# A change to a kernel

A Trainium2 kernel in raw Bass. Each change is traced through the code before it is run; then its result is given, and at the end why.

## The inputs

From the reference program:

~~~python
D_MODEL = 1024
BATCH = 1
SEQ = 256
DEPTH = 2
CTX_LEN = 256
GRID_W = 64
N_MIXERS = 2
EXPAND = 2
D_INNER = EXPAND * D_MODEL
MLSTM_HEADS = 4
MLSTM_HEAD_DIM = D_INNER // MLSTM_HEADS
CHUNK = 64
CONV_K = 3
FOURIER_GROUPS = 8
FOURIER_GROUP_DIM = D_INNER // FOURIER_GROUPS
N_MLSTM_LAYERS = (DEPTH + 1) // 2
N_FOURIER_LAYERS = DEPTH // 2
LAST_MLSTM = ((DEPTH - 1) // N_MIXERS) * N_MIXERS
EPS = 1e-6
H = MLSTM_HEADS
DH = MLSTM_HEAD_DIM
N_EVEN = (DEPTH + 1) // 2
N_ODD = DEPTH // 2
D_A = D_MODEL // 2
A_CONV = 3
D_B = D_MODEL // 2
POOL_WINDOWS = (2, 4, 8, 16)
POOL_GROUPS = len(POOL_WINDOWS)
POOL_GC = D_B // POOL_GROUPS
EV_IN = 3 * D_A + D_B
EV_MIX = D_A + D_B
D_C = D_MODEL // 2
HEAD_DIM = 64
H_C = D_C // HEAD_DIM
Q_BLOCK = 128
D_D = D_MODEL // 2
D_CONV = 31
OD_IN = 3 * D_C + H_C + 2 * D_D
OD_MIX = D_C + D_D
D_FF = int(math.ceil((8 * D_MODEL / 3) / 256) * 256)
ALPHA = (2.0 * DEPTH) ** 0.25
BETA = (8.0 * DEPTH) ** -0.25
LN_EPS = 1e-5
def setup_inputs(seed=0):
    out = dict(first_inputs(seed))
    for name, value in second_inputs(seed + 1).items():
        if name != "x":
            out[name + "_2"] = value
    return out
def setup_inputs(seed=0):
    import zlib
    import numpy as np
    out = dict(_drawn_inputs(seed))
    spreads = {}
    factors = {'m_conv_b': 2.893,
     'm_b_i': 21.848,
     'od_forget_b_2': 39.488,
     'od_dw_b_2': 8.0,
     'od_cn_g_2': 6.015,
     'od_cn_b_2': 21.749}
    for name, (base, spread) in spreads.items():
        noise = np.random.default_rng([zlib.crc32(name.encode()), seed]).standard_normal(out[name].shape)
        drawn = base * np.exp(spread * noise) if base else spread * noise
        out[name] = __import__('jax').numpy.asarray(drawn.astype(out[name].dtype))
    for name, factor in factors.items():
        out[name] = (out[name] * factor).astype(out[name].dtype)
    return out
~~~

## The kernel

This version passes the check below. Parts that the changes do not touch are left out, as marked.

~~~python
from contextlib import ExitStack
import numpy as np
import concourse.bass as bass
from concourse import mybir
F32 = mybir.dt.float32
F32R = mybir.dt.float32r
ALU = mybir.AluOpType
ACT = mybir.ActivationFunctionType
AX = mybir.AxisListType
P = 128
D = 1024
KD = D // P
SEQ = 256
CTX = 256
TOK = CTX + SEQ
E = 2048
KE = E // P
HEADS = 4
DH = E // HEADS
HC = DH // P
# ... lines 21 to 25 left out
KF = FF // P
HALF = 512
KH = HALF // P
FH = 8
FD = 64
TAPS = 31
# ... lines 32 to 36 left out
RING = 2
DFT_H = GD // 2 + 1
DFT_C = 2 * DFT_H
UNROLL = 4
SLOT = 2048
N_ADA0, N_XM, N_QK, N_OZ, N_ADA1, N_MOUT = 8, 8, 8, 16, 16, 8
N_FIN, N_FOUT, N_EVIN, N_EVOUT = 16, 8, 8, 4
N_FFI, N_FFO, N_ODIN, N_ODOUT = KF, KF // 2, 10, 4
STARTS = {}
# ... lines 46 to 51 left out
    STARTS[_name] = _at
    _at += _n
SLOTS = _at
# ... lines 55 to 82 left out
def since(kind, name):
    total = 0
    for other, (n, centred, split, keep) in NORMS.items():
        if other == name:
            return total
        total += {"mean": centred, "centred": centred * n, "var": 1, "root": 1, "hi": split * n,
                  "split": split * n, "out": keep * n}.get(kind, n)
class Chain:
    def __init__(self, eng, sem):
        self.eng, self.sem, self.base, self.n = eng, sem, 0, 0
    def step(self, ins):
        ins.then_inc(self.sem, 1)
        self.n += 1
    def join(self, back=0):
        self.eng.wait_ge(self.sem, self.base + self.n - back)
    def enter(self, i, per):
        self.start, self.per = self.n, per
        self.base, self.n = i * per + self.start, 0
    def leave(self, rounds):
        assert self.n == self.per, (self.n, self.per)
        self.base, self.n = 0, self.start + rounds * self.per
def program(nc, w_in, x_in, ctx_in, vec_in, vec2_in, cst_in, dft_in, fsel_in, row_in, out):
    with ExitStack() as ctx:
        sems = {}
        def S(name):
            if name not in sems:
                sems[name] = ctx.enter_context(nc.semaphore(name))
            return sems[name]
# ... lines 111 to 113 left out
        ring = sb("ring", (P, RING, SLOT))
# ... lines 115 to 119 left out
        rows = sb("rows", (FH, 8))
        ones_d = sb("ones_d", (P, P))
        ones_h = sb("ones_h", (P, P))
# ... lines 123 to 125 left out
        eps = sb("eps", (P, 2))
        rstd = sb("rstd", (P, TOK))
# ... lines 128 to 173 left out
        g_hi = sc("g_hi", (P, KF, SEQ), F32R)
        g_lo = sc("g_lo", (P, KF, SEQ), F32R)
        sq = sc("sq", (P, KD, SEQ))
        gate = sc("gate", (P, 2, SEQ))
        gated = sc("gated", (P, 4, SEQ))
        vec2 = sc("vec2", (P, VECS2))
        pad_a = sc("pad_a", (P, KH, 32 + SEQ))
# ... lines 181 to 193 left out
        acc31 = sc("acc31", (P, KH, SEQ))
        logit = sc("logit", (P, FH, 2, SEQ))
        probT = sc("probT", (P, 2, 2, SEQ))
        vtok = sc("vtok", (P, 2, HALF))
        frow = sc("frow", (FH, 5, SEQ))
        fsel = sc("fsel", (FH, FH, P))
        stat = sc("stat", (P, 3, 2 * FH))
        second.close()
        ps = ctx.enter_context(nc.psum_tensor("ps", [P, 8, 512], F32))
        def vcol(name, k=0, n=1):
            if name in VEC:
                return vec[:, bass.ds(VEC[name][0] + k, n)]
            return vec2[:, bass.ds(VEC2[name][0] + k, n)]
        def cc(name, a=0, b=None):
            o, n = CST[name]
            return cst[:, o + a:o + (n if b is None else b)]
        ident = cc("ident")
        gate_w = vcol("gate_w", 0, 48 * 16).rearrange("p (c g) -> p c g", g=16)
        forget_w = vcol("forget_w", 0, KD * FH).rearrange("p (k f) -> p k f", f=FH)
        pool_w = vcol("pool_w", 0, KH * P).rearrange("p (g d) -> p g d", d=P)
        wide_tiles = [w[:, :, :].rearrange("p s (k n) -> p s k n", k=8) for w in (w_hi, w_lo)]
        head_tiles = [w[:, :, :].rearrange("p s (k n) -> p s k n", k=4) for w in (w_hi, w_lo)]
        deep_tiles = [w[:, :, :].rearrange("p s (k n) -> p s k n", k=2) for w in (w_hi, w_lo)]
        acc = ps[:, 4:8, :].rearrange("p b n -> p (b n)").rearrange("p (m t) -> p m t", t=SEQ)
        mean_ps = ps[:, 0, 0:SEQ]
        var_ps = ps[:, 1, 0:SEQ]
        def wide(a, n):
            return a.rearrange("p (o t) -> p o t", o=1).to_broadcast([P, n, a.shape[1]])
        loaded = [S(f"weights_loaded_{s}") for s in range(RING)]
        block = ctx.enter_context(nc.Block())
        @block.sync
# ... lines 225 to 238 stand in the diff
                sp.dma_start(out[:, k], X[:, k, :]).then_inc(S("result_stored"), 16)
            sp.wait_ge(S("result_stored"), 32)
        @block.tensor
        def _(pe):
            mm = nc.tensor.matmul
            def slot(q0, body, t, u, i=0):
                for half in range(2):
                    pe.wait_ge(S("lo_ready"), i * (2 * UNROLL) + (2 * (q0 + u) + half + 1))
                    body(t, u % 4, (q0 + u) % 2, half)\
                        .then_inc(S("slot_done") if half else S("half_used"), 1)
            def walk(n, q0, body):
                for t in range(min(n, UNROLL)):
                    slot(q0, body, t, t)
                at = UNROLL
                if n // UNROLL > 2:
                    with pe.Fori(1, n // UNROLL) as i:
                        for u in range(UNROLL):
                            slot(q0, body, i * UNROLL + u, u, i)
                    at = n // UNROLL * UNROLL
                for t in range(at, n):
                    slot(q0, body, t, t)
            def triple(dst, w, x, start, stop):
                (w_h, w_l), (x_h, x_l) = w, x
                mm(dst, w_h, x_h, start=start, stop=False, skip_group_check=True)
                mm(dst, w_h, x_l, start=False, stop=False, skip_group_check=True)
                return mm(dst, w_l, x_h, start=False, stop=stop, skip_group_check=True)
            def project(n, name, x, moved, norm=None, before=0, last_slot=None):
                def body(t, u, s, half):
                    if half == 0 and (not isinstance(t, int) or t >= 4):
                        pe.wait_ge(moved, t + (before - 3))
                    if half == 0 and last_slot is not None and t == n - 1:
                        last_slot()
                    for k in range(4 * half, 4 * half + 4):
                        if norm is not None and isinstance(t, int) and t == 0:
                            pe.wait_ge(S("norm_split"), since("split", norm) + k + 1)
                        for b in range(2):
                            last = triple(ps[:, u, b * SEQ:(b + 1) * SEQ],
                                          [w[:, s, k, b * P:(b + 1) * P] for w in wide_tiles],
                                          [a[:, k, :] for a in x], k == 0 and b == 0, k == KD - 1)
                    return last
                walk(n, STARTS[name], body)
            def summing(x, wait, slots):
                def body(t, u, s, half):
                    wait(t * 2 + half, t)
                    for m in range(KD):
                        last = triple(acc[:, m, :], [w[:, s, half, m * P:(m + 1) * P] for w in deep_tiles],
                                      [a[:, t * 2 + half, :] for a in x],
                                      isinstance(t, int) and t == 0 and half == 0 and m % 2 == 0, half == 1)
                        if t == slots - 1 and half == 1 and m in (1, 3, 5):
                            last.then_inc(S("bank_summed"), 1)
                    return last
                return body
            def accumulate(n, name, x, wait):
                walk(n, STARTS[name], summing(x, wait, n))
            def column_sum(dst, weight, src, n, ready, done, before=0):
                for k in range(n):
                    if ready is not None:
                        pe.wait_ge(ready, before + k + 1)
                    last = mm(dst, weight, src(k), start=(k == 0), stop=(k == n - 1))
                last.then_inc(done, 1)
            pe.wait_ge(S("silc_split"), 1)
            def ada_rows(q, bank):
                def body(t, u, s, half):
                    for k in range(4 * half, 4 * half + 4):
                        for w in wide_tiles:
                            last = mm(ps[0:4, bank, u * SEQ:(u + 1) * SEQ], silc_parts[:, k, :], w[:, s, k, :],
                                      start=(k == 0 and w is wide_tiles[0]),
                                      stop=(k == KD - 1 and w is wide_tiles[1]), skip_group_check=True)
                    return last
                for u in range(2):
                    slot(q, body, u, u)
            def ada_turn(pair, bank, col):
                pe.wait_ge(S("ada_moved"), pair + 1)
# ... lines 312 to 315 left out
            for pair in range(N_ADA0 // 2):
                if pair >= 2:
                    pe.wait_ge(S("ada_moved"), pair - 1)
# ... lines 319 to 328 left out
            def xm_slot(t, u, i):
                for half in range(2):
                    pe.wait_ge(S("lo_ready"), i * 4 + (2 * (STARTS["xm"] + u) + half + 1))
# ... lines 332 to 348 left out
            for hd in range(HEADS):
                for part in range(2):
                    for half in range(2):
                        pe.wait_ge(S("lo_ready"), 2 * (STARTS["qk"] + 2 * hd + part) + half + 1)
# ... lines 353 to 436 left out
            def out_slots(a, z):
                body = summing((y_hi, y_lo), lambda c, t: pe.wait_ge(S("y_ready"), c // HC + 1), N_MOUT)
# ... lines 439 to 450 left out
            for n in range(HEADS):
# ... lines 452 to 454 left out
                pair = N_ADA0 // 2 + 2 * n
# ... lines 456 to 515 left out
            accumulate(N_FOUT, "fout", (g_hi, g_lo), lambda c, t: pe.wait_ge(S("fy_split"), c // 2 + 1))
# ... lines 517 to 524 left out
            accumulate(N_EVOUT, "evout", (g_hi, g_lo), lambda c, t: pe.wait_ge(S("evmix_split"), max(c + 1, KH)))
# ... lines 526 to 532 left out
            def forget():
                pe.wait_ge(S("norm_out"), since("out", "ffn0") + KD)
                for k in range(KD):
                    last = mm(ps[0:FH, 4, 0:SEQ], forget_w[:, k, :], X[:, k, :], start=(k == 0),
                              stop=(k == KD - 1))
                last.then_inc(S("forget_done"), 1)
            def odd_in(t, u, s, half):
                if half == 0 and t >= 4:
                    pe.wait_ge(S("odin_moved"), t - 3)
                if half == 0 and t == 3:
                    forget()
                for k in range(4 * half, 4 * half + 4):
                    if t == 0:
                        pe.wait_ge(S("norm_split"), since("split", "ffn0") + k + 1)
                    for b in range(2):
                        w = [a[:, s, k, b * P:(b + 1) * P] for a in wide_tiles]
                        x = [a[:, k, :] for a in (x_hi, x_lo)]
                        if t >= 8:
                            w, x = [a[:, k, b * P:(b + 1) * P] for a in (x_hi, x_lo)], \
                                [a[:, s, k, :] for a in wide_tiles]
                        last = triple(ps[:, u, b * SEQ:(b + 1) * SEQ], w, x, k == 0 and b == 0, k == KD - 1)
                return last
            walk(N_ODIN, STARTS["odin"], odd_in)
            pe.wait_ge(S("cum_ready"), 1)
# ... lines 557 to 569 stand in the diff
                    mm(ps[:, (hd + 2) % 4, t * SEQ:t * SEQ + n], U[lo:lo + FD, hd // 2, t * P:(t + 1) * P],
                       U[lo:lo + FD, KH + hd // 2, 0:n], start=True, stop=False)
# ... lines 572 to 584 stand in the diff
                    pe.wait_ge(S("probT_moved"), hd - 1)
                b = hd % 2
                nc.tensor.transpose(ps[:, b, 0:P], logit[:, hd, 0, 0:P], ident)
                nc.tensor.transpose(ps[:, b, P:2 * P], logit[:, hd, 1, 0:P], ident)
# ... lines 589 to 594 stand in the diff
                    turn(hd + 1)
# ... lines 596 to 608 stand in the diff
        def _(act):
            do = nc.scalar.activation
            chain = Chain(act, S("act_order"))
            def hi(q, i=0, per=0):
                if isinstance(q, int) and q >= SLOTS:
                    return
                act.wait_ge(loaded[q % RING], i * (16 * per // RING) + (q // RING + 1) * 16)
                for half in range(2):
                    if q >= 2:
                        act.wait_ge(S("slot_done" if half else "half_used"), i * per + (q - 1))
                    part = slice(half * SLOT // 2, (half + 1) * SLOT // 2)
                    do(w_hi[:, q % 2, part], ring[:, q % RING, part], ACT.Copy).then_inc(S("hi_ready"), 1)
            def load_root():
                chain.join()
                chain.step(do(warm[:, :], eps[:, 0:1], ACT.Sqrt))
            def units(n, name, body=None):
                q0 = STARTS[name]
                def unit(t, u, i=0):
                    if body is None and isinstance(t, int) and t == n - 1:
                        load_root()
                    hi(q0 + u + 2, i, UNROLL)
# ... lines 630 to 633 left out
                at = UNROLL
                if n // UNROLL > 2:
# ... lines 636 to 638 left out
                    at = (n // UNROLL - 1) * UNROLL
# ... lines 640 to 647 left out
            do(silc_parts[:, :, 0:2], silc[:, :, :], ACT.Copy).then_inc(S("silc_rounded"), 1)
# ... lines 649 to 655 left out
            act.dma_start(rows[:, :], row_in).then_inc(S("rows_ready"), 16)
            hi(2)
            act.wait_ge(S("ctx_ready"), 16)
            for k in range(KD):
                do(V[:, k, 0:CTX], xconv[:, k, 0:CTX], ACT.Square).then_inc(S("squares_0"), 1)
# ... lines 661 to 663 left out
            do(rstd[:, :], ps[:, 6, :], ACT.Sqrt, bias=eps[:, 0:1]).then_inc(S("root_0"), 1)
            hi(N_ADA0 - 2)
            hi(N_ADA0 - 1)
            for k in range(KD):
                if k in (0, 3):
                    hi(STARTS["xm"] + k // 3)
                for t, col, dst in ((0, 1, hc), (1, 0, hl)):
                    act.wait_ge(S("scaled_0"), 2 * k + t + 1)
                    do(dst[:, 0, k, :], V[:, k, t * CTX:t * CTX + SEQ], ACT.Identity,
                       bias=modl[:, k, col:col + 1]).then_inc(S("h_rounded"), 1)
# ... lines 674 to 678 left out
            def silu(i, u):
                for b in range(2):
                    act.wait_ge(S("conv_done"), i * 4 + (2 * u + b + 1))
                    a = xconv[:, i * 4 + (2 * u + b), :]
                    do(a, a, ACT.Silu).then_inc(S("xconv_ready"), 1)
# ... lines 684 to 691 left out
            def round_head(hd):
                if hd:
                    act.wait_ge(S("slot_done"), STARTS["qk"] + 2 * hd)
                for k in range(HC):
                    act.wait_ge(S("xconv_ready"), HC * hd + k + 1)
                    do(xsplit[:, 0, k, :], xconv[:, HC * hd + k, :], ACT.Copy).then_inc(S("xc_rounded"), 1)
# ... lines 698 to 755 left out
            def weigh(hd):
# ... lines 757 to 765 left out
                for d, t, lo, hi in ((0, 0, 0, SEQ), (0, 1, 0, SEQ), (0, 2, P, SEQ),
                                     (1, 0, 0, SEQ), (1, 1, 0, SEQ), (1, 3, 0, P)):
                    chain.step(do(w[:, d, t, lo:hi], ps[:, 0, d * SEQ + lo:d * SEQ + hi], ACT.Exp,
                                  bias=gcol[:, d, t, hd:hd + 1]))
# ... lines 770 to 778 left out
            def move_values(hd):
# ... lines 780 to 782 left out
                at = 4 if hd < HEADS - 1 else 0
                do(work(2 * (hd % 2)), ps[:, at:at + 2, :].rearrange("p b (c j) -> p (b c) j", c=2), ACT.Copy)\
                    .then_inc(S("heads_moved"), 1)
            def squares(hd):
# ... lines 787 to 790 left out
            def root(hd):
# ... lines 792 to 823 left out
            def norm(name, bias, n=KD, src=X, centred=True, split=True, keep=True):
                for k in range(n):
                    kind = "centred" if centred else "in"
                    act.wait_ge(S(f"norm_{kind}"), since(kind, name) + k + 1)
                    do(sq[:, k, :], src[:, k, :], ACT.Square).then_inc(S("norm_squares"), 1)
                act.wait_ge(S("norm_var"), since("var", name) + 1)
                e = 1 if centred else 0
                do(rstd[:, 0:SEQ], var_ps, ACT.Sqrt, bias=eps[:, e:e + 1]).then_inc(S("norm_root"), 1)
                def shift(dst, k, done):
                    act.wait_ge(S("norm_scaled"), since("scaled", name) + k + 1)
                    if bias is None:
                        do(dst[:, k, :], sq[:, k, :], ACT.Copy).then_inc(done, 1)
                    else:
                        do(dst[:, k, :], sq[:, k, :], ACT.Identity, bias=bias(k)).then_inc(done, 1)
# ... lines 838 to 857 left out
            for t in range(N_FIN):
                hi(STARTS["fin"] + t + 2)
                move_fin(t, t % 4)
                if t == 9:
                    act.wait_ge(S("dft_ready"), 16)
                    do(dft_parts[0], dft[:, :, :], ACT.Copy).then_inc(S("dft_rounded"), 1)
            for g in range(GROUPS):
                if g >= 2:
                    act.wait_ge(S("f_done"), g - 1)
                for n in range(2):
                    act.wait_ge(S("pq_done"), 2 * g + n + 1)
                    do(pq[0][:, g % 2, n, :], ps[:, 2 * (g % 2) + n, 0:DFT_C], ACT.Copy).then_inc(S("pq_rounded"), 1)
# ... lines 870 to 884 left out
            def feed_forward(l):
                def gating(t, u):
# ... lines 887 to 889 left out
                    do(gate[:, u % 2, :], ps[:, u, 0:SEQ], ACT.Silu).then_inc(S("gate_ready"), 1)
                units(N_FFI, f"ffi{l}", gating)
                units(N_FFO, f"ffo{l}")
                norm(f"ffn{l}", lambda k: vcol(f"ffn_b{l}", k), split=l == 0)
            feed_forward(0)
            def move_odin(t, u):
                act.wait_ge(S("slot_done"), STARTS["odin"] + t + 1)
                if t < 4:
                    if t >= 2:
                        act.wait_ge(S("odin_moved"), t - 1)
                    do(gate[:, t % 2, :], ps[:, t, SEQ:2 * SEQ], ACT.Sigmoid).then_inc(S("glu_ready"), 1)
                    return
                if t == 4:
                    act.wait_ge(S("odin_moved"), 4)
                if t < 8:
                    dst = U[:, 2 * (t - 4):2 * (t - 4) + 2, :]
                else:
                    dst = vtok[:, :, (t - 8) * SEQ:(t - 7) * SEQ]
                do(dst, ps[:, u, :].rearrange("p (b j) -> p b j", b=2), ACT.Copy)\
                    .then_inc(S("odin_moved"), 1)
            for t in range(N_ODIN):
                hi(STARTS["odin"] + t + 2)
# ... lines 912 to 923 stand in the diff
                    last = do(a, a, ACT.Exp, scale=FD ** -0.5, bias=stat[:, 1, 2 * hd + t:2 * hd + t + 1],
                              accum_out=stat[:, 2, 2 * hd + t:2 * hd + t + 1])
# ... lines 926 to 940 stand in the diff
                    act.wait_ge(S("attn_done"), hd - 1)
# ... lines 942 to 947 stand in the diff
            norm("mix1", lambda k: vcol("mix_b1", k))
            feed_forward(1)
        @block.gpsimd
        def _(pool):
            pair_op = nc.gpsimd.tensor_tensor
            def lo(q):
                for half in range(2):
                    pool.wait_ge(S("hi_ready"), 2 * q + half + 1)
                    part = slice(half * SLOT // 2, (half + 1) * SLOT // 2)
                    pair_op(w_lo[:, q % 2, part], ring[:, q % RING, part], w_hi[:, q % 2, part],
                        ALU.subtract).then_inc(S("lo_ready"), 1)
            pool.wait_ge(S("lo_ready"), 2 * STARTS["xm"])
            for q in range(STARTS["xm"], STARTS["qk"] + 2):
                lo(q)
            pool.wait_ge(S("slot_done"), STARTS["oz"])
            pool.wait_ge(S("vec_ready"), 16)
            for c in range(KE):
                a = xconv[:, c, CTX:TOK]
                nc.gpsimd.tensor_scalar(a, a, vcol("skip", c), None, ALU.mult).then_inc(S("skip_ready"), 1)
# ... lines 967 to 971 left out
            for t in range(N_OZ // 2):
# ... lines 973 to 976 left out
                for a in (o_sb[:, c, :], xconv[:, c, CTX:TOK]):
                    pair_op(a, a, z_sb[:, c, :], ALU.mult).then_inc(S("z_applied"), 1)
# ... lines 979 to 982 left out
            def rest_of_y(hd):
                pool.wait_ge(S("y_rounded"), hd + 1)
                c = slice(HC * hd, HC * hd + HC)
                pair_op(y_lo[:, c, :], work(2 * (hd % 2)), y_hi[:, c, :], ALU.subtract).then_inc(S("y_ready"), 1)
            pool.wait_ge(S("lo_ready"), 2 * (STARTS["ada1"] + 2))
# ... lines 988 to 994 left out
            for g in range(GROUPS):
                pool.wait_ge(S("fy_rounded"), g + 1)
                c = slice(2 * g, 2 * g + 2)
                pair_op(g_lo[:, c, :], zf[:, c, :], g_hi[:, c, :], ALU.subtract).then_inc(S("fy_split"), 1)
            pool.wait_ge(S("norm_in"), since("in", "rmsf") + KD)
            for a in (pad_a, pad_b, pad_c, pad_d):
                nc.gpsimd.memset(a[:, :, 0:32], 0.0).then_inc(S("pads_clear"), 1)
            for c in range(2 * KH):
                pool.wait_ge(S("evmix_rounded"), c + 1)
                src = U[:, 3 * KH + c if c < KH else c - KH, :]
                pair_op(g_lo[:, c, :], src, g_hi[:, c, :], ALU.subtract).then_inc(S("evmix_split"), 1)
            def feed_forward(l):
                def rest(t, u):
                    pool.wait_ge(S("ffi_rounded"), t + (N_FFI * l + 1))
                    pair_op(g_lo[:, t, :], gated[:, u, :], g_hi[:, t, :], ALU.subtract).then_inc(S("ffi_split"), 1)
                for t in range(4):
                    rest(t, t)
                with pool.Fori(1, N_FFI // 4) as i:
                    for u in range(4):
                        rest(i * 4 + u, u)
                for t in range(N_FFI // 4 * 4, N_FFI):
                    rest(t, t % 4)
# ... lines 1017 to 1029 stand in the diff
            v = nc.vector
            chain = Chain(dve, S("dve_order"))
            def lo(q, i=0, per=0, halves=(0, 1)):
                if isinstance(q, int) and q >= SLOTS:
                    return
                for half in halves:
                    dve.wait_ge(S("hi_ready"), i * (2 * per) + (2 * q + half + 1))
                    part = slice(half * SLOT // 2, (half + 1) * SLOT // 2)
                    v.tensor_tensor(w_lo[:, q % 2, part], ring[:, q % RING, part], w_hi[:, q % 2, part],
                                    ALU.subtract).then_inc(S("lo_ready"), 1)
            def units(n, name, body=None):
                q0 = STARTS[name]
                for t in range(min(n, UNROLL)):
                    lo(q0 + t + 2, halves=() if body is None and t == n - 1 else (0, 1))
                    if body is not None:
                        body(t, t)
                at = UNROLL
                if n // UNROLL > 2:
                    with dve.Fori(1, n // UNROLL - 1) as i:
                        for u in range(UNROLL):
                            lo(q0 + u + 2, i, UNROLL)
                            if body is not None:
                                body(i * UNROLL + u, u)
                    at = (n // UNROLL - 1) * UNROLL
# ... lines 1054 to 1060 left out
            v.memset(ones_h[:, :], 1.0 / HALF).then_inc(S("ones_ready"), 1)
# ... lines 1062 to 1068 left out
            for pair in range(N_ADA0 // 2):
# ... lines 1070 to 1075 left out
                dve.wait_ge(S("slot_done"), 2 * pair + 2)
                if pair >= 2:
                    dve.wait_ge(S("ada_turned"), pair - 1)
                v.tensor_copy(arow[:, pair % 2, :], ps[0:4, 2 + pair % 2, :]).then_inc(S("ada_moved"), 1)
# ... lines 1080 to 1088 left out
            v.scalar_tensor_tensor(scl[:, KD:2 * KD], modl[:, KD:2 * KD, 0], 1.0, vcol("norm_g0", 0, KD),
                                   ALU.add, ALU.mult).then_inc(S("mod0_ready"), 1)
# ... lines 1091 to 1100 left out
            for k in range(KD):
                v.scalar_tensor_tensor(V[:, k, 0:CTX], xconv[:, k, 0:CTX], scl[:, k:k + 1], rstd[:, 0:CTX],
                                       ALU.mult, ALU.mult).then_inc(S("scaled_0"), 1)
                v.scalar_tensor_tensor(V[:, k, CTX:TOK], X[:, k, :], scl[:, KD + k:KD + k + 1],
                                       rstd[:, CTX:TOK], ALU.mult, ALU.mult).then_inc(S("scaled_0"), 1)
# ... lines 1106 to 1134 left out
            def split_head(hd):
                for k in range(HC):
                    dve.wait_ge(S("xc_rounded"), HC * hd + k + 1)
                    v.tensor_tensor(xsplit[:, 1, k, :], xconv[:, HC * hd + k, :], xsplit[:, 0, k, :],
                                    ALU.subtract).then_inc(S("xc_split"), 1)
# ... lines 1140 to 1338 left out
            norm("rms1", lambda k: scl[:, 2 * KD + k:2 * KD + k + 1], False,
                 bias=lambda k: modl[:, 3 * KD + k, 0:1], late=STARTS["fin"] + 1)
# ... lines 1341 to 1351 left out
            def rest_of_pq(g):
                for n in range(2):
                    dve.wait_ge(S("pq_rounded"), 2 * g + n + 1)
                    v.tensor_tensor(pq[1][:, g % 2, n, :], ps[:, 2 * (g % 2) + n, 0:DFT_C], pq[0][:, g % 2, n, :],
                                    ALU.subtract).then_inc(S("pq_moved"), 1)
            rest_of_pq(0)
            for g in range(GROUPS):
# ... lines 1359 to 1365 left out
                v.tensor_copy(g_hi[:, 2 * g:2 * g + 2, :], a).then_inc(S("fy_rounded"), 1)
# ... lines 1367 to 1394 left out
            def taps():
                chain.join()
                for t in range(KH):
                    chain.step(v.tensor_scalar(U[:, t, :], pad_d[:, t, 30:30 + SEQ], vcol("ev_conv", 3 * t), None,
                                               ALU.mult))
                for k in (1, 2):
                    for t in range(KH):
                        chain.join(KH - 1)
                        chain.step(v.scalar_tensor_tensor(U[:, t, :], pad_d[:, t, 30 + k:30 + k + SEQ],
                                                          vcol("ev_conv", 3 * t + k), U[:, t, :],
                                                          ALU.mult, ALU.add))
            def pool_out():
                dve.wait_ge(S("pool_done"), 1)
                for g in range(KH):
# ... lines 1409 to 1412 left out
                    v.tensor_copy(g_hi[:, g, :], U[:, 3 * KH + g, :]).then_inc(S("evmix_rounded"), 1)
# ... lines 1414 to 1438 left out
            for t in range(KH):
                chain.join(KH - 1 - t)
                v.tensor_copy(g_hi[:, KH + t, :], U[:, t, :]).then_inc(S("evmix_rounded"), 1)
# ... lines 1442 to 1445 left out
            def feed_forward(l):
                def gating(t, u):
# ... lines 1448 to 1450 left out
                    v.tensor_tensor(gated[:, u, :], gate[:, u % 2, :], ps[:, u, SEQ:2 * SEQ], ALU.mult)\
                        .then_inc(S("ffi_moved"), 1)
                    dve.wait_ge(S("ffi_moved"), t + (N_FFI * l + 1))
                    v.tensor_copy(g_hi[:, t, :], gated[:, u, :]).then_inc(S("ffi_rounded"), 1)
# ... lines 1455 to 1457 left out
                norm(f"ffn{l}", lambda k: vcol(f"ffn_g{l}", k), True, bias=lambda k: vcol(f"ffn_b{l}", k),
                     split=l == 0, late=STARTS[after[f"ffo{l}"]] + 1)
            feed_forward(0)
            chain.step(v.memset(frow[:, 4, :], 1.0))
            def gated_unit(t):
                dve.wait_ge(S("glu_ready"), t + 1)
                v.tensor_tensor(pad_a[:, t, 32:], gate[:, t % 2, :], ps[:, t, 0:SEQ], ALU.mult)\
                    .then_inc(S("odin_moved"), 1)
            def taps(k, pair):
                for t in pair:
                    chain.join(1)
# ... lines 1469 to 1566 stand in the diff
                 late=STARTS["ffi1"] + 1)
            feed_forward(1)
def _columns(a):
    a = np.asarray(a)
    return np.moveaxis(a.reshape(*a.shape[:-1], -1, P), -1, 0)
def _wide_slots(w, order=None):
    blocks = w.reshape(KD, P, -1, P)
    if order is not None:
        blocks = blocks[:, :, order]
# ... lines 1576 to 1582 left out
def _stream(a):
# ... lines 1584 to 1588 left out
    w_in = _wide_slots(a["m_w_in"][0])
# ... lines 1590 to 1624 left out
    def put(name, value, rows=P):
# ... lines 1626 to 1639 left out
def kernel(**inputs):
# ... lines 1641 to 1643 left out
    rows = np.zeros((FH, 8), np.float32)
# ... lines 1645 to 1658 left out
~~~

## The check

Each version is built for the chip and then run in the instruction-level simulator with its race detector on. The run must end, and the outputs must be finite and agree with the reference within bounds. A version can fail by a data race, a semaphore race, a deadlock, NaN or inf, wrong values, a read of memory that it has not written, or a refusal by the build. The simulator fills memory that was never written with NaN and refuses most reads of bytes that still belong to an earlier tile.

## Change 1, to the kernel above

~~~diff
--- before.py
+++ after.py
@@ -225,14 +225,20 @@
         def _(sp):
             for s in range(RING):
                 sp.dma_start(ring[:, s, :], w_in[s]).then_inc(loaded[s], 16)
-            with sp.Fori(0, SLOTS // RING - 1) as i:
-                for s in range(RING):
-                    sp.wait_ge(S("lo_ready"), i * (2 * RING) + 2 * s + 2)
-                    sp.dma_start(ring[:, s, :], w_in[i * RING + (RING + s)]).then_inc(loaded[s], 16)
-            for s in range(SLOTS % RING):
-                q = SLOTS - 1
+            def load_run(a, z):
+                with sp.Fori(a // RING - 1, z // RING - 1) as i:
+                    for s in range(RING):
+                        sp.wait_ge(S("lo_ready"), i * (2 * RING) + 2 * s + 2)
+                        sp.dma_start(ring[:, s, :], w_in[i * RING + (RING + s)]).then_inc(loaded[s], 16)
+            turned = range(STARTS["odout"] // RING * RING, -(-STARTS["ffi1"] // RING) * RING)
+            load_run(RING, turned.start)
+            for q in turned:
+                at = q
+                if STARTS["odout"] <= q < STARTS["ffi1"]:
+                    at = STARTS["odout"] + (q - STARTS["odout"] + N_ODOUT // 2) % N_ODOUT
                 sp.wait_ge(S("lo_ready"), 2 * (q - RING) + 2)
-                sp.dma_start(ring[:, q % RING, :], w_in[q]).then_inc(loaded[q % RING], 16)
+                sp.dma_start(ring[:, q % RING, :], w_in[at]).then_inc(loaded[q % RING], 16)
+            load_run(turned.stop, SLOTS)
             for half in range(2):
                 k = slice(half * KD // 2, (half + 1) * KD // 2)
                 sp.wait_ge(S("norm_out"), since("out", "ffn1") + (half + 1) * KD // 2)
@@ -557,13 +563,9 @@
             pe.wait_ge(S("fsel_ready"), 16)
             for hd in range(FH):
                 pe.wait_ge(S("odin_moved"), 8 if hd < 2 else N_ODIN)
-                if hd == 4:
-                    column_sum(ps[:, 4, 0:SEQ], ones_h[:, :], lambda k: acc31[:, k, :], KH, S("norm_in"),
-                               S("norm_mean"), since("in", "conv"))
-                    column_sum(ps[:, 5, 0:SEQ], ones_h[:, :], lambda k: sq[:, k, :], KH, S("norm_squares"),
-                               S("norm_var"), since("squares", "conv"))
                 if hd >= 4:
                     pe.wait_ge(S("logits_moved"), hd - 3)
+                    pe.wait_ge(S("logits_copied"), hd - 3)
                 lo = FD * (hd % 2)
                 for t in range(2):
                     n = P * (t + 1)
@@ -572,13 +574,6 @@
                     last = mm(ps[:, (hd + 2) % 4, t * SEQ:t * SEQ + n], fsel[:, hd, :],
                               frow[:, 3, 0:n], start=False, stop=True)
                 last.then_inc(S("logits_done"), 1)
-            def mixed(c, t):
-                pe.wait_ge(S("conv_split"), min(c, KH - 1) + 1)
-                if c >= KH:
-                    pe.wait_ge(S("attn_split"), c - KH + 1)
-            body = summing((g_hi, g_lo), mixed, N_ODOUT)
-            for t in range(N_ODOUT // 2):
-                slot(STARTS["odout"], body, t, t)
             def turn(hd):
                 pe.wait_ge(S("prob_ready"), hd + 1)
                 if hd >= 2:
@@ -589,6 +584,7 @@
                 nc.tensor.transpose(ps[:, b, 3 * P:4 * P], logit[:, hd, 1, P:2 * P], ident)\
                     .then_inc(S("probT_done"), 1)
             pe.wait_ge(S("logits_moved"), FH)
+            pe.wait_ge(S("logits_copied"), FH)
             turn(0)
             for hd in range(FH):
                 if hd + 1 < FH:
@@ -596,13 +592,34 @@
                 pe.wait_ge(S("probT_moved"), hd + 1)
                 b, lo, c = hd % 2, FD * (hd % 2), hd // 2
                 if c >= 2 and hd % 2 == 0:
-                    pe.wait_ge(S("attn_moved"), c - 1)
+                    pe.wait_ge(S("attn_split"), c - 1)
                 mm(ps[lo:lo + FD, 2 + c % 2, 0:SEQ], vtok[:, 0, hd * FD:(hd + 1) * FD], probT[:, b, 0, :],
                    start=True, stop=False, skip_group_check=True)
                 mm(ps[lo:lo + FD, 2 + c % 2, P:SEQ], vtok[:, 1, hd * FD:(hd + 1) * FD], probT[:, b, 1, P:SEQ],
                    start=False, stop=True, skip_group_check=True).then_inc(S("attn_done"), 1)
-            for t in range(N_ODOUT // 2, N_ODOUT):
+            def mixed_slot(t):
+                def body(t, u, s, half):
+                    c = (KH + 2 * t + half) % (2 * KH)
+                    if c >= KH:
+                        pe.wait_ge(S("attn_split"), c - KH + 1)
+                    else:
+                        pe.wait_ge(S("conv_split"), c + 1)
+                    for m in range(KD):
+                        last = triple(acc[:, m, :], [w[:, s, half, m * P:(m + 1) * P] for w in deep_tiles],
+                                      [a[:, c, :] for a in (g_hi, g_lo)],
+                                      t == 0 and half == 0 and m % 2 == 0, half == 1)
+                        if t == N_ODOUT - 1 and half == 1 and m in (1, 3, 5):
+                            last.then_inc(S("bank_summed"), 1)
+                    return last
                 slot(STARTS["odout"], body, t, t)
+            mixed_slot(0)
+            column_sum(mean_ps, ones_h[:, :], lambda k: acc31[:, k, :], KH, S("norm_in"),
+                       S("norm_mean"), since("in", "conv"))
+            mixed_slot(1)
+            column_sum(var_ps, ones_h[:, :], lambda k: sq[:, k, :], KH, S("norm_squares"),
+                       S("norm_var"), since("squares", "conv"))
+            mixed_slot(2)
+            mixed_slot(3)
             norm("mix1", True)
             feed_forward(1)
         @block.scalar
@@ -912,12 +929,10 @@
                 move_odin(t, t % 4)
                 if t == 4:
                     softplus_of_minus(frow[:, 0, :], frow[:, 1, :], S("forget_moved"), S("forget_log"))
-            for k in range(KH):
-                act.wait_ge(S("norm_centred"), since("centred", "conv") + k + 1)
-                do(sq[:, k, :], acc31[:, k, :], ACT.Square).then_inc(S("norm_squares"), 1)
-            act.wait_ge(S("norm_var"), since("var", "conv") + 1)
-            do(rstd[:, 0:SEQ], ps[:, 5, 0:SEQ], ACT.Sqrt, bias=eps[:, 1:2]).then_inc(S("norm_root"), 1)
-            for hd in range(FH):
+            def copied(hd):
+                act.wait_ge(S("logits_done"), hd + 1)
+                do(logit[:, hd, 1, 0:P], ps[:, (hd + 2) % 4, 2 * P:3 * P], ACT.Copy).then_inc(S("logits_copied"), 1)
+            def exponentials(hd):
                 act.wait_ge(S("max_ready"), hd + 1)
                 for t in range(2):
                     a = logit[:, hd, t, :]
@@ -926,15 +941,24 @@
                     if t == 0:
                         chain.step(last)
                 last.then_inc(S("exp_ready"), 1)
-                if hd == 1:
-                    for k in range(KH):
-                        act.wait_ge(S("norm_scaled"), since("scaled", "conv") + k + 1)
-                        do(g_hi[:, k, :], acc31[:, k, :], ACT.Silu, bias=vcol("cn_b", k))\
-                            .then_inc(S("conv_hi"), 1)
-                        do(sq[:, k, :], acc31[:, k, :], ACT.Silu, bias=vcol("cn_b", k))\
-                            .then_inc(S("conv_whole"), 1)
-            hi(STARTS["odout"] + 2)
-            hi(STARTS["odout"] + 3)
+            def weighed(hd):
+                act.wait_ge(S("sum_ready"), hd + 1)
+                for t in range(2):
+                    a = logit[:, hd, t, :]
+                    last = do(a, a, ACT.Copy, scale=stat[:, 2, 2 * hd + t:2 * hd + t + 1])
+                    if t == 0:
+                        chain.step(last)
+                last.then_inc(S("prob_ready"), 1)
+            for hd in range(FH + 2):
+                if hd < FH:
+                    copied(hd)
+                if 1 <= hd <= FH:
+                    exponentials(hd - 1)
+                if hd >= 2:
+                    weighed(hd - 2)
+            def round_attention(c):
+                act.wait_ge(S("attn_done"), 2 * c + 2)
+                do(g_hi[:, KH + c, :], ps[:, 2 + c % 2, 0:SEQ], ACT.Copy).then_inc(S("attn_rounded"), 1)
             for hd in range(FH):
                 act.wait_ge(S("probT_done"), hd + 1)
                 if hd >= 2:
@@ -942,6 +966,20 @@
                 chain.step(do(probT[:, hd % 2, 0, :], ps[:, hd % 2, 0:SEQ], ACT.Copy))
                 do(probT[:, hd % 2, 1, P:SEQ], ps[:, hd % 2, 3 * P:4 * P], ACT.Copy)\
                     .then_inc(S("probT_moved"), 1)
+                if hd % 2 and hd >= 3:
+                    round_attention((hd - 3) // 2)
+            round_attention(KH - 1)
+            load_root()
+            hi(STARTS["odout"] + 2)
+            for k in range(KH):
+                act.wait_ge(S("norm_centred"), since("centred", "conv") + k + 1)
+                do(sq[:, k, :], acc31[:, k, :], ACT.Square).then_inc(S("norm_squares"), 1)
+            hi(STARTS["odout"] + 3)
+            act.wait_ge(S("norm_var"), since("var", "conv") + 1)
+            do(rstd[:, 0:SEQ], var_ps, ACT.Sqrt, bias=eps[:, 1:2]).then_inc(S("norm_root"), 1)
+            for k in range(KH):
+                act.wait_ge(S("norm_scaled"), since("scaled", "conv") + k + 1)
+                do(sq[:, k, :], acc31[:, k, :], ACT.Silu, bias=vcol("cn_b", k)).then_inc(S("conv_whole"), 1)
             hi(STARTS["odout"] + 4)
             load_root()
             hi(STARTS["odout"] + 5)
@@ -1017,13 +1055,6 @@
             pool.wait_ge(S("norm_in"), since("in", "mix0") + KD)
             nc.gpsimd.memset(logit[:, :, 0, P:SEQ], NEG).then_inc(S("logit_clear"), 1)
             feed_forward(0)
-            pool.wait_ge(S("lo_ready"), 2 * (STARTS["odin"] + 2))
-            for q in range(STARTS["odin"] + 2, STARTS["odout"] + 2):
-                lo(q)
-            for c in range(KH):
-                pool.wait_ge(S("attn_rounded"), c + 1)
-                pair_op(g_lo[:, KH + c, :], gated[:, c, :], g_hi[:, KH + c, :], ALU.subtract)\
-                    .then_inc(S("attn_split"), 1)
             feed_forward(1)
         @block.vector
         def _(dve):
@@ -1469,98 +1500,106 @@
                     chain.step(v.scalar_tensor_tensor(acc31[:, t, :], pad_a[:, t, bass.ds(k + 2, SEQ)],
                                                       vcol("dw_w", k * KH + t), acc31[:, t, :],
                                                       ALU.mult, ALU.add))
-            def looped_taps(k0, pair):
-                with dve.Fori(0, 2) as i:
-                    chain.enter(i, 2 * 7)
-                    for k in range(7):
-                        taps(i * 7 + (k0 + k), pair)
-                chain.leave(2)
-            for pair in ((0, 1), (2, 3)):
-                for t in pair:
-                    if t < 2:
-                        gated_unit(t)
-                    dve.wait_ge(S("odin_moved"), t + 1)
-                    chain.step(v.tensor_scalar(acc31[:, t, :], pad_a[:, t, 2:2 + SEQ], vcol("dw_w", t),
-                                               vcol("dw_b", t), ALU.mult, ALU.add))
-                looped_taps(1, pair)
-                if pair[0] == 0:
-                    gated_unit(2)
-                    gated_unit(3)
-                    dve.wait_ge(S("forget_done"), 1)
-                    v.tensor_scalar(frow[:, 0, :], ps[0:FH, 4, 0:SEQ], rows[0:FH, 4:5], None, ALU.add)\
-                        .then_inc(S("forget_moved"), 1)
-                looped_taps(15, pair)
-                taps(TAPS - 2, pair)
+            def convolved(k0, k1, pair):
+                for k in range(k0, k1):
+                    taps(k, pair)
+            def first_tap(t):
+                dve.wait_ge(S("odin_moved"), t + 1)
+                chain.step(v.tensor_scalar(acc31[:, t, :], pad_a[:, t, 2:2 + SEQ], vcol("dw_w", t),
+                                           vcol("dw_b", t), ALU.mult, ALU.add))
+            def final_tap(pair):
                 chain.join()
                 for t in pair:
                     v.scalar_tensor_tensor(acc31[:, t, :], pad_a[:, t, TAPS + 1:TAPS + 1 + SEQ],
                                            vcol("dw_w", (TAPS - 1) * KH + t), acc31[:, t, :],
                                            ALU.mult, ALU.add).then_inc(S("norm_in"), 1)
-                if pair[0] == 0:
-                    dve.wait_ge(S("forget_log"), 1)
-                    chain.step(v.scalar_tensor_tensor(frow[:, 0, :], frow[:, 0, :], 0.0, frow[:, 1, :],
-                                                      ALU.min, ALU.subtract))
-                    chain.join()
-                    chain.step(v.tensor_tensor_scan(frow[:, 2, :], frow[:, 4, :], frow[:, 0, :], 0.0,
-                                                    ALU.mult, ALU.add))
-                    chain.join()
-                    v.tensor_scalar(frow[:, 3, :], frow[:, 2, :], -float(FD) ** 0.5, None, ALU.mult)\
-                        .then_inc(S("cum_ready"), 1)
-            dve.wait_ge(S("norm_mean"), since("mean", "conv") + 1)
-            for k in range(KH):
-                v.tensor_tensor(acc31[:, k, :], acc31[:, k, :], ps[:, 4, 0:SEQ], ALU.subtract)\
-                    .then_inc(S("norm_centred"), 1)
-            dve.wait_ge(S("norm_centred"), since("centred", "conv") + KH)
+            for t in (0, 1):
+                lo(STARTS["odin"] + 2 + t)
+                gated_unit(t)
+                first_tap(t)
+            convolved(1, 3, (0, 1))
+            lo(STARTS["odin"] + 4)
+            gated_unit(2)
+            convolved(3, 6, (0, 1))
+            lo(STARTS["odin"] + 5)
+            gated_unit(3)
+            dve.wait_ge(S("forget_done"), 1)
+            v.tensor_scalar(frow[:, 0, :], ps[0:FH, 4, 0:SEQ], rows[0:FH, 4:5], None, ALU.add)\
+                .then_inc(S("forget_moved"), 1)
+            for t in range(6, 10):
+                convolved(4 * t - 18, 4 * t - 14, (0, 1))
+                lo(STARTS["odin"] + t)
+            dve.wait_ge(S("forget_log"), 1)
+            chain.step(v.scalar_tensor_tensor(frow[:, 0, :], frow[:, 0, :], 0.0, frow[:, 1, :],
+                                              ALU.min, ALU.subtract))
+            chain.join()
+            chain.step(v.tensor_tensor_scan(frow[:, 2, :], frow[:, 4, :], frow[:, 0, :], 0.0,
+                                            ALU.mult, ALU.add))
+            chain.join()
+            v.tensor_scalar(frow[:, 3, :], frow[:, 2, :], -float(FD) ** 0.5, None, ALU.mult)\
+                .then_inc(S("cum_ready"), 1)
+            convolved(22, 26, (0, 1))
+            lo(STARTS["odout"])
+            convolved(26, TAPS - 1, (0, 1))
+            final_tap((0, 1))
+            lo(STARTS["odout"] + 1)
+            for t in (2, 3):
+                first_tap(t)
             def masked(hd):
                 dve.wait_ge(S("logits_done"), hd + 1)
                 a = ps[:, (hd + 2) % 4, :]
                 chain.step(v.tensor_tensor(logit[:, hd, 0, 0:P], a[:, 0:P], cc("mask_b"), ALU.add))
-                chain.step(v.tensor_tensor(logit[:, hd, 1, P:SEQ], a[:, 3 * P:4 * P], cc("mask_b"), ALU.add))
-                v.tensor_copy(logit[:, hd, 1, 0:P], a[:, 2 * P:3 * P]).then_inc(S("logits_moved"), 1)
+                v.tensor_tensor(logit[:, hd, 1, P:SEQ], a[:, 3 * P:4 * P], cc("mask_b"), ALU.add)\
+                    .then_inc(S("logits_moved"), 1)
             def maximum(hd):
                 dve.wait_ge(S("logits_moved"), hd + 1)
+                dve.wait_ge(S("logits_copied"), hd + 1)
                 chain.step(v.tensor_reduce(stat[:, 0, 2 * hd:2 * hd + 2], logit[:, hd, :, :], AX.X, ALU.max))
                 chain.join()
                 v.tensor_scalar(stat[:, 1, 2 * hd:2 * hd + 2], stat[:, 0, 2 * hd:2 * hd + 2], -FD ** -0.5, None,
                                 ALU.mult).then_inc(S("max_ready"), 1)
+            def sum_inverse(hd):
+                dve.wait_ge(S("exp_ready"), hd + 1)
+                r = stat[:, 2, 2 * hd:2 * hd + 2]
+                v.reciprocal(r, r).then_inc(S("sum_ready"), 1)
             dve.wait_ge(S("logit_clear"), 1)
-            chain.join()
-            for hd in range(FH):
-                masked(hd)
-                if hd >= 1:
+            for hd in range(FH + 2):
+                if hd < FH:
+                    masked(hd)
+                if 1 <= hd <= FH:
                     chain.join()
                     maximum(hd - 1)
-                if hd == 2:
-                    dve.wait_ge(S("norm_root"), since("root", "conv") + 1)
-                    chain.step(v.reciprocal(rstd[:, 0:SEQ], rstd[:, 0:SEQ]))
-                    chain.join()
-                    for k in range(KH):
-                        v.scalar_tensor_tensor(acc31[:, k, :], acc31[:, k, :], vcol("cn_g", k), rstd[:, 0:SEQ],
-                                               ALU.mult, ALU.mult).then_inc(S("norm_scaled"), 1)
-                if hd == 6:
-                    for k in range(KH):
-                        dve.wait_ge(S("conv_hi"), k + 1)
-                        dve.wait_ge(S("conv_whole"), k + 1)
-                        v.tensor_tensor(g_lo[:, k, :], sq[:, k, :], g_hi[:, k, :], ALU.subtract)\
-                            .then_inc(S("conv_split"), 1)
+                if hd >= 2:
+                    sum_inverse(hd - 2)
+                convolved(1 + hd, 2 + hd, (2, 3))
+            for c in range(KH):
+                convolved(11 + 3 * c, 14 + 3 * c, (2, 3))
+                dve.wait_ge(S("attn_rounded"), c + 1)
+                v.tensor_tensor(g_lo[:, KH + c, :], ps[:, 2 + c % 2, 0:SEQ], g_hi[:, KH + c, :], ALU.subtract)\
+                    .then_inc(S("attn_split"), 1)
+            convolved(23, TAPS - 1, (2, 3))
+            final_tap((2, 3))
+            lo(STARTS["odout"] + 2)
+            dve.wait_ge(S("norm_mean"), since("mean", "conv") + 1)
+            for k in range(KH):
+                v.tensor_tensor(acc31[:, k, :], acc31[:, k, :], mean_ps, ALU.subtract)\
+                    .then_inc(S("norm_centred"), 1)
+            lo(STARTS["odout"] + 3)
+            dve.wait_ge(S("norm_root"), since("root", "conv") + 1)
+            chain.step(v.reciprocal(rstd[:, 0:SEQ], rstd[:, 0:SEQ]))
             chain.join()
-            maximum(FH - 1)
-            for hd in range(FH):
-                dve.wait_ge(S("exp_ready"), hd + 1)
-                r = stat[:, 2, 2 * hd:2 * hd + 2]
-                chain.step(v.reciprocal(r, r))
-                chain.join()
-                chain.step(v.tensor_scalar(logit[:, hd, 0, :], logit[:, hd, 0, :], r[:, 0:1], None, ALU.mult))
-                v.tensor_scalar(logit[:, hd, 1, :], logit[:, hd, 1, :], r[:, 1:2], None, ALU.mult)\
-                    .then_inc(S("prob_ready"), 1)
-            dve.wait_ge(S("lo_ready"), 2 * (STARTS["odout"] + 2))
-            lo(STARTS["odout"] + 2)
-            lo(STARTS["odout"] + 3)
-            for c in range(KH):
-                dve.wait_ge(S("attn_done"), 2 * c + 2)
-                v.tensor_copy(gated[:, c, :], ps[:, 2 + c % 2, 0:SEQ]).then_inc(S("attn_moved"), 1)
-                dve.wait_ge(S("attn_moved"), c + 1)
-                v.tensor_copy(g_hi[:, KH + c, :], gated[:, c, :]).then_inc(S("attn_rounded"), 1)
+            dve.wait_ge(S("norm_centred"), since("centred", "conv") + KH)
+            for k in range(KH):
+                v.scalar_tensor_tensor(acc31[:, k, :], acc31[:, k, :], vcol("cn_g", k), rstd[:, 0:SEQ],
+                                       ALU.mult, ALU.mult).then_inc(S("norm_scaled"), 1)
+            for k in range(KH + 1):
+                if k < KH:
+                    dve.wait_ge(S("conv_whole"), k + 1)
+                    v.tensor_copy(g_hi[:, k, :], sq[:, k, :]).then_inc(S("conv_hi"), 1)
+                if k:
+                    dve.wait_ge(S("conv_hi"), k)
+                    v.tensor_tensor(g_lo[:, k - 1, :], sq[:, k - 1, :], g_hi[:, k - 1, :], ALU.subtract)\
+                        .then_inc(S("conv_split"), 1)
             lo(STARTS["ffi1"])
             residual("mix1", "odout", 4, scaled_term)
             norm("mix1", lambda k: vcol("mix_g1", k), True, bias=lambda k: vcol("mix_b1", k),
~~~

### Trace

1. The hunks, in order.
 - Sync: the load loop becomes `load_run`, a Python run over `turned`, then `load_run` again; touches `ring`, `loaded`, `lo_ready`, and the order of the odout slots.
 - Tensor, logits: the conv column sums leave banks 4 and 5; a wait on `logits_copied` is added.
 - Tensor, odout: the first two slots leave this place; `turn` is preceded by `logits_copied` 8.
 - Tensor, attention: `attn_moved` becomes `attn_split`; `mixed_slot(0..3)` is interleaved with sums into banks 0 and 1.
 - Scalar: `copied`, `exponentials`, `weighed`, `round_attention`, and the conv norm moved later.
 - GpSimd: the `lo` calls for odin and the attention split are removed.
 - Vector: unrolled taps, `lo` for odin and odout, the attention split, `conv_hi`.

2. Load ranges. D_FF is 2816, so KF = 22. The slots sum to 64+16+8+8+4+22+11+10+4+22+11 = 180. In the order suggested by the names, odin = 133, odout = 143, ffi1 = 147. `turned` is range(142, 148).
 The first run has i = 0..69 and loads q = 2..141. The last has i = 73..88 and loads 148..179. Since 180 is even, no slot is lost.
 For i = 73, s = 0 the wait is 294 = 2*(148-2)+2. The Python waits have the same form, so the ring slot is always released by `lo`.

3. Is the permuted order matched? q = 143..146 load w_in 145, 146, 143, 144. The body uses `c = (KH + 2 * t + half) % (2 * KH)`: t=0 gives 4,5; t=1 gives 6,7; t=2 gives 0,1; t=3 gives 2,3. Weights 145 and 146 carry chunks 4..7. They match.
 Start flags fall only at t=0, half 0, even m, once per bank, which suits the rule that a first matmul clears the whole bank's bits.

4. Who makes `lo` for 135..144 now? Vector: `lo(STARTS["odin"] + 2 + t)` gives 135, 136; then 137, 138; t=6..9 gives 139..142; then 143, 144, 145, 146, 147. Each occurs once, in order, and `late=STARTS["ffi1"] + 1` names 148. The removed GpSimd calls leave no second incrementer here.

5. Does the odin phase lock?
 - Scalar `hi(135)` needs slot 133 done, whose `lo` precedes this phase. Vector then does lo(135), gated_unit(0).
 - For t=4 Scalar runs `hi(137+2)` = hi(139), needing slot 137, which needs lo(137) and `odin_moved` 1; both exist. `move_odin(4)` wants `odin_moved` 4, and gated_unit(3) is issued before Vector's lo(139).
 - `forget_log` comes from Scalar's t=4 softplus, before Vector's wait for it.
 - Last: hi(144) needs slot 142, so lo(142), which is issued before `lo(STARTS["odout"] + 1)`. It closes.

6. Taps. Pair (0,1): 1..2, 3..5, then `4 * t - 18` gives 6..21, 22..25, 26..29, final 30. Pair (2,3): the ten trips give 1..10, four groups give 11..22, then 23..29, final 30. Every tap occurs once.
 `chain.join(1)` leaves only the neighbour tile's step open; interleaved chain steps make the wait stricter. `final_tap` joins everything.

7. Softmax pipeline. Scalar: copied(0); copied(1), exp(0); copied(2), exp(1), weighed(0). Vector: masked(0); masked(1), maximum(0); masked(2), maximum(1), sum_inverse(0). sum_inverse(0) needs exp(0), already issued; weighed(0) needs it. At trip 9 sum_inverse(7) waits `exp_ready` 8, supplied at Scalar trip 8.
 `maximum` waits both `logits_moved` and `logits_copied`, so Scalar's columns 0:128 of half 1 are written first. The NEG columns follow `logit_clear`.
 The per-partition `scale=stat[...]` in a Copy is the affine scale operand of the activation as the Trainium skill's ScalarE page describes it, and is legal in SBUF.

8. Same bank, two engines. `masked(hd)` reads columns 0:128 and 384:512 of bank (hd+2)%4 on Vector; `copied(hd)` reads 256:384 on Scalar. Both start at `logits_done` hd+1 and nothing orders them. The Trainium skill's PSUM page says that Scalar and Vector reads of one bank and quadrant collide on silicon, even at disjoint columns.
 Is this a data race in the check's sense? No byte is shared and neither access writes PSUM. The overwrite for hd+4 waits on both engines. In SBUF the destinations are disjoint: 0:P by Scalar, P:SEQ by Vector. A bank check that counts two reads would fire here; one that needs a write would not. This stays open.

9. Attention. Transposes write banks 0 and 1 after both logits counts reach 8. Banks 2 and 3 take products. At hd=4 the PE waits `attn_split` 1; Scalar's round_attention(0) follows its hd=3 move and needs `attn_done` 2, already given; Vector splits after taps 11..13. At hd=6 `attn_split` 2 comes from round_attention(1), after Scalar's hd=5. No cycle.
 Scalar reads the product bank first, then Vector after `attn_rounded`, so these two reads are ordered, and the PE reuse waits for the second.

10. Conv norm. PE: mixed 0, mean, mixed 1, variance, mixed 2, 3.
 - hi(145) needs slot 143, which needs lo(143) and `attn_split` 2: available.
 - Vector lo(145), then waits the mean. The mean needs `norm_in`, issued by `final_tap((2, 3))` before lo(145).
 - Scalar squares precede hi(146), which needs slot 144 and so `attn_split` 4: available. The variance follows.
 - Root, scale, `conv_whole`, `conv_hi`, `conv_split`, then mixed 2. hi(147) needs slot 145 and follows the Silu loop. It closes.

11. Overwrites. Bank 0's last reader is the probT move of hd=6, bank 1's of hd=7; the PE passed `probT_moved` 8. Banks 4..7: the forget read finished before `cum_ready`. `sq` is overwritten by Silu only after `norm_scaled`, behind the root, behind the variance sum. `acc31` is scaled after the squares for the same reason. `g_hi` and `g_lo` were last read by ffo0, which the PE finished before odin.
 `conv_hi` at k is waited for before the subtraction of chunk k-1 reads it.

12. Weighing. Slot order, weight permutation, tap counts, counts of every renamed semaphore and the waiting chains all close. The riskiest new access is `ps[:, (hd + 2) % 4, 2 * P:3 * P]` on Scalar beside Vector's reads of that bank. Reuse is closed by `pe.wait_ge(S("logits_copied"), hd - 3)`. What remains is a pair of reads of disjoint bytes, a hazard on silicon, with no write in it for a race detector to report. The forecast is a pass, with a bank conflict as the chief alternative.

Verdict before the run: it passes the check (chance of passing: 66 in 100).

### Result

The version failed with a data race.

~~~text
PsumBankConflict: PSUM bank conflict (core 0): DVE READ(ps) and the earlier Activation READ(ps) both use PSUM bank 2, partitions 0-31, and nothing orders them: the earlier instruction is Activation instruction #690 and engine DVE is only synchronized with Activation instructions through #688.
Prior Instruction I-9511 : ACT Activation wait:S[logits_done]>=1 out=[dt.float32@logit_set+256:[[4096, 128], [1, 128]]] in=[dt.float32@ps_set+1280:[[4096, 128], [1, 128]], 0, 1, 0] func=ActivationFunctionType.Copy  update:S[logits_copied]++1
Current Instruction I-12635 : DVE TensorTensor wait:S[logits_done]>=1 out=[dt.float32@logit_set:[[4096, 128], [1, 128]]] in=[dt.float32@ps_set+1024:[[4096, 128], [1, 128]], dt.float32@cst_set+256:[[978, 128], [1, 128]]] op=AluOpType.add  update:S[dve_order]++1
~~~

## Trying a fix

Step 8 found it: DVE's I-12635 is `masked(0)` on columns 0:128 of bank 2 (1024), Activation's I-9511 is `copied(0)` on 256:384 (1280). Both wait only for `logits_done`>=1. `masked` must also wait for `logits_copied`, which every trip's bank needs.

~~~diff
--- before.py
+++ after.py
@@ -1548,4 +1548,5 @@
             def masked(hd):
                 dve.wait_ge(S("logits_done"), hd + 1)
+                dve.wait_ge(S("logits_copied"), hd + 1)
                 a = ps[:, (hd + 2) % 4, :]
                 chain.step(v.tensor_tensor(logit[:, hd, 0, 0:P], a[:, 0:P], cc("mask_b"), ALU.add))
~~~

Scalar's single read of the bank increments `logits_copied`, so both Vector reads now follow it, and PE reuse already waits for both engines. The new wait closes no cycle: before `copied(hd)` Scalar needs only `maximum(hd-2)` and `sum_inverse(hd-3)`, both issued in Vector's trip hd-1, before `masked(hd)`. The attention split is already ordered by `attn_rounded`. A second fault hidden later in the convolution norm or the slot stream is the main risk. Chance of passing: 85 in 100.

The patched version passed the check.

The pass confirms that ordering Scalar's read before both of Vector's removes the conflict and deadlocks nothing in the simulator; the patched version was not run on a chip. It cures the fault; for each head it gives up the overlap of Scalar's read with Vector's, and Vector may no longer read first. The forecast's "needs only" is too narrow: from `hd` = 4, `logits_done` also rests on `masked(hd-4)` through PE's `logits_moved` wait, which closes no cycle.

## Why change 1 failed

The removed `v.tensor_copy(logit[:, hd, 1, 0:P], a[:, 2 * P:3 * P])` had kept the third read on Vector's own queue, so no handoff was needed. The rule, from the Trainium skill's PSUM page, is that two engines may not touch one bank and quadrant at once. On a chip the result would be harmed if the reads overlap: the page reports error 1004 and mostly wrong data for colliding readers. This kernel was not run on a chip.

The trace in hindsight. The forecast was wrong, and step 8 is where it could have been right. It found the very pair, saw that "nothing orders them", and recalled that Scalar and Vector reads of one bank collide. It then asked whether a byte is shared or a write is present, and left the matter open. Step 12 settled it without evidence: "with no write in it for a race detector to report".

That put a byte-level test in place of the bank rule. The check reports an unordered pair of reads by two engines in one bank and quadrant as a data race too, and the PSUM page includes reads against reads. The printed waits on `logits_done` beside the shared index `(hd + 2) % 4` were enough to see it.

The counts in steps 2, 3 and 6 hold: 180 slots, loads 2 to 141 and 148 to 179, chunks 4, 5, 6, 7, 0, 1, 2, 3, and each tap once. Step 9 did apply an ordering test between Scalar's and Vector's reads of the product banks, closed there by `attn_rounded`; the logits reads lacked such a wait, and the patched version supplies it with `logits_copied`.

To carry over. When a change moves an access to a PSUM bank to another engine, check that a chain of semaphore waits orders it with every access that a different engine makes to the same bank and quadrant, even if their columns are disjoint and neither writes PSUM.
